# A change to a kernel

A Trainium2 kernel in raw Bass. Each change is traced through the code before it is run; then its result is given, and at the end why.

## The inputs

From the reference program:

~~~python
D_MODEL = 1024
BATCH = 1
SEQ = 128
DEPTH = 2
DEC_BATCH = 1
DEC_SEQ = 128
PAST_LEN = 128
GRID_W = 64
N_EVEN = (DEPTH + 1) // 2
N_ODD = DEPTH // 2
N_MOD = 6
EPS = 1e-6
H_A = 4
DH_A = 64
W_A = H_A * 2 * DH_A
Q_BLOCK = 128
ROPE_BASE = 10000.0
AXIS_FREQS = DH_A // 4
H_B = 4
DK_B = 128
DV_B = 128
W_B = H_B * DV_B
CONV_K = 5
DELTA_CHUNK = 64
IN_EVEN = 3 * W_A + 4 * W_B + 4 * H_B
W_C = D_MODEL
C_GROUPS = 4
C_CHUNK = 128
N_GROUPS = 4
E_PER_GROUP = 8
N_EXPERTS = N_GROUPS * E_PER_GROUP
TOP_K = 2
D_EXPERT = 256
kernel_name = "hybrid_diff_deltanet_gmlp_hmoe_prefix_step"
_drawn_inputs = setup_inputs
def setup_inputs(seed: int = 0) -> dict:
    key = jax.random.key(seed)
    ks = iter(jax.random.split(key, 40))
    nrm = lambda shape, s: jax.random.normal(next(ks), shape, jnp.float32) * s
    gain = lambda shape: 1.0 + nrm(shape, 0.1)
    d = D_MODEL
    return {
        "x_prompt": nrm((BATCH, SEQ, d), 1.0),
        "x_sample": nrm((DEC_BATCH, DEC_SEQ, d), 1.0),
        "cache_k": nrm((DEC_BATCH, N_EVEN, PAST_LEN, H_A, 2 * DH_A), 1.0),
        "cache_v": nrm((DEC_BATCH, N_EVEN, PAST_LEN, H_A, 2 * DH_A), 1.0),
        "state_fwd": nrm((DEC_BATCH, N_EVEN, H_B, DK_B, DV_B), 0.1),
        "state_bwd": nrm((DEC_BATCH, N_EVEN, H_B, DK_B, DV_B), 0.1),
        "c": nrm((DEC_BATCH, d), 1.0),
        "c_ctx": nrm((d,), 1.0),
        "norm_mix": gain((DEPTH, d)),
        "norm_ffn": gain((DEPTH, d)),
        "w_mod": nrm((DEPTH, d, N_MOD * d), d ** -0.5),
        "b_mod": nrm((DEPTH, N_MOD * d), 0.02),
        "w_in_even": nrm((N_EVEN, d, IN_EVEN), d ** -0.5),
        "conv_w": nrm((N_EVEN, CONV_K, 3 * W_B), CONV_K ** -0.5),
        "a_log": jnp.log(jax.random.uniform(next(ks), (N_EVEN, 2, H_B), jnp.float32, 1.0, 16.0)),
        "dt_bias": jnp.log(jnp.expm1(jax.random.uniform(next(ks), (N_EVEN, 2, H_B), jnp.float32, 0.001, 0.1))),
        "delta_norm": gain((N_EVEN, DV_B)),
        "lam_q": nrm((N_EVEN, 2, DH_A), 0.1),
        "lam_k": nrm((N_EVEN, 2, DH_A), 0.1),
        "subln": gain((N_EVEN, 2 * DH_A)),
        "w_out_even": nrm((N_EVEN, W_A + W_B, d), (W_A + W_B) ** -0.5),
        "w_in_odd": nrm((N_ODD, d, 2 * W_C), d ** -0.5),
        "sgu_ln_g": gain((N_ODD, W_C)),
        "sgu_ln_b": nrm((N_ODD, W_C), 0.02),
        "w_spatial": nrm((N_ODD, C_GROUPS, C_CHUNK, C_CHUNK), C_CHUNK ** -0.5),
        "b_spatial": 1.0 + nrm((N_ODD, C_GROUPS, C_CHUNK), 0.1),
        "w_out_odd": nrm((N_ODD, W_C, d), W_C ** -0.5),
        "w_router_group": nrm((DEPTH, d, N_GROUPS), d ** -0.5),
        "b_router_group": nrm((DEPTH, N_GROUPS), 0.01),
        "w_router_expert": nrm((DEPTH, d, N_EXPERTS), d ** -0.5),
        "b_router_expert": nrm((DEPTH, N_EXPERTS), 0.01),
        "w_exp_gate": nrm((DEPTH, N_EXPERTS, d, D_EXPERT), d ** -0.5),
        "w_exp_up": nrm((DEPTH, N_EXPERTS, d, D_EXPERT), d ** -0.5),
        "w_exp_down": nrm((DEPTH, N_EXPERTS, D_EXPERT, d), D_EXPERT ** -0.5),
        "final_norm": gain((d,)),
    }
def setup_inputs(seed=0):
    import zlib
    import numpy as np
    out = dict(_drawn_inputs(seed))
    spreads = {}
    factors = {'b_router_group': 4.215, 'sgu_ln_b': 2.808, 'b_router_expert': 2.669}
    for name, (base, spread) in spreads.items():
        noise = np.random.default_rng([zlib.crc32(name.encode()), seed]).standard_normal(out[name].shape)
        drawn = base * np.exp(spread * noise) if base else spread * noise
        out[name] = jnp.asarray(drawn.astype(out[name].dtype))
    for name, factor in factors.items():
        out[name] = (out[name] * factor).astype(out[name].dtype)
    return out
~~~

## The kernel

This version passes the check below. Parts that the changes do not touch are left out, as marked.

~~~python
import numpy as np
from contextlib import ExitStack
import concourse.bass as bass
from concourse import mybir
F32 = mybir.dt.float32
I32 = mybir.dt.int32
ALU = mybir.AluOpType
ACT = mybir.ActivationFunctionType
AX = mybir.AxisListType
P = 128
D = 1024
KT = D // P
NB = 2
T = NB * P
DEPTH = 2
N_MOD = 6
MT = N_MOD * KT
EPS = 1e-6
H = 4
DH = 64
WA = H * P
LAM_INIT = 0.8 - 0.6
CONV_K = 5
# ... lines 24 to 28 left out
PAIRS = NE // 2
LEVELS = 7
RING = 6
# ... lines 32 to 37 stand in the diff
C_SIN = C_COS + DH
# ... lines 39 to 43 left out
NC_COLS = C_LEV + 2 * LEVELS * P
# ... lines 45 to 49 left out
V_CONV = V_FIN + KT
V_DN = V_CONV + CONV_K * 3 * H
V_SUB = V_DN + 1
NV = V_SUB + 1
# ... lines 54 to 82 left out
class Semaphores:
    def __init__(self, sem):
# ... lines 85 to 93 left out
        self.a_fin = sem("a_fin")
        self.a_gelu = sem("a_gelu")
        self.a_gv = sem("a_gv")
        self.a_h = sem("a_h")
        self.a_hr = sem("a_hr")
        self.a_kd = sem("a_kd")
        self.a_l2 = sem("a_l2")
        self.a_lnr = sem("a_lnr")
        self.a_lx = sem("a_lx")
        self.a_mrow = sem("a_mrow")
        self.a_ors = sem("a_ors")
        self.a_osq = sem("a_osq")
# ... lines 106 to 109 left out
        self.a_rstd = sem("a_rstd")
        self.a_silu = sem("a_silu")
        self.a_silu_c = sem("a_silu_c")
        self.a_sq = sem("a_sq")
        self.a_sqc = sem("a_sqc")
        self.a_sqv = sem("a_sqv")
        self.a_st = sem("a_st")
        self.a_vn = sem("a_vn")
# ... lines 118 to 123 stand in the diff
        self.ld_levels = sem("ld_levels")
        self.ld_odd = sem("ld_odd")
        self.ld_router = sem("ld_router")
        self.ld_small = sem("ld_small")
        self.ld_state = sem("ld_state")
# ... lines 129 to 141 left out
        self.stored = sem("stored")
# ... lines 143 to 150 left out
        self.t_hr = sem("t_hr")
# ... lines 152 to 154 left out
        self.t_last = sem("t_last")
        self.t_ld = sem("t_ld")
        self.t_lg = sem("t_lg")
        self.t_lx = sem("t_lx")
        self.t_mod = sem("t_mod")
        self.t_ms = sem("t_ms")
        self.t_mx = sem("t_mx")
        self.t_o = sem("t_o")
# ... lines 163 to 169 left out
        self.t_u = sem("t_u")
        self.t_v = sem("t_v")
        self.t_vec = sem("t_vec")
        self.t_vn = sem("t_vn")
        self.t_wo = sem("t_wo")
        self.t_ws = sem("t_ws")
        self.t_x = sem("t_x")
        self.used = sem("used")
        self.v_a = sem("v_a")
# ... lines 179 to 181 left out
        self.v_cen = sem("v_cen")
        self.v_chain = sem("v_chain")
# ... lines 184 to 188 left out
        self.v_fin = sem("v_fin")
# ... lines 190 to 192 left out
        self.v_h = sem("v_h")
        self.v_hr = sem("v_hr")
        self.v_kd = sem("v_kd")
        self.v_l2 = sem("v_l2")
        self.v_last = sem("v_last")
# ... lines 198 to 200 left out
        self.v_mix = sem("v_mix")
        self.v_mixed = sem("v_mixed")
# ... lines 203 to 211 left out
        self.v_x = sem("v_x")
        self.v_xn = sem("v_xn")
        self.v_xt = sem("v_xt")
        self.v_y = sem("v_y")
# ... lines 216 to 223 left out
def build(nc, I, O):
    ctx = ExitStack()
    with ctx:
        def sem(name):
            return ctx.enter_context(nc.semaphore(name))
        S = Semaphores(sem)
# ... lines 230 to 234 left out
        xT = sb("xT", [P, KT, NB, P])
        hT = sb("hT", [P, KT, NB, P])
        const = sb("const", [P, NC_COLS])
        cols = sb("cols", [P, NV])
        condT = sb("condT", [P, NB, KT])
        modT = sb("modT", [P, DEPTH * MT, NB])
        mulA = sb("mulA", [P, 2 * DEPTH, KT, NB])
        rstd = sb("rstd", [P, T])
# ... lines 243 to 247 left out
        route_i = sb("route_i", [1, DEPTH, 16], I32)
# ... lines 249 to 254 stand in the diff
        epsc = const[:, C_EPS:C_EPS + 1]
        onec = const[:, C_EPS + 1:C_EPS + 2]
        def level(d, lev):
            o = C_LEV + (d * LEVELS + lev) * P
            return const[:, o:o + P]
        def part(at, shape):
            n = int(np.prod(shape))
            v = scratch[:, at:at + n]
            if len(shape) == 2:
                v = v.rearrange("p (a b) -> p a b", b=shape[1])
            elif len(shape) == 3:
                v = v.rearrange("p (a b c) -> p a b c", b=shape[1], c=shape[2])
            elif len(shape) == 4:
                v = v.rearrange("p (a b c d) -> p a b c d", b=shape[1], c=shape[2], d=shape[3])
            return v
        def bcast_mid(v, n):
            return v.unsqueeze(1).to_broadcast([P, n, v.shape[1]])
        def bcast_last(v, n):
            return v.unsqueeze(2).to_broadcast([P, v.shape[1], n])
        bank = [psum[:, b, :] for b in range(8)]
        def heads(v):
            return v.rearrange("p (h n) -> p h n", h=H)
# ... lines 277 to 292 left out
        sqx = part(E0 + 11872, (KT, T))
        osq = [part(E0 + 8288 + t * 2 * WA, (WA,)) for t in range(NB)]
        ors = [part(E0 + 8288 + t * 2 * WA + WA, (WA,)) for t in range(NB)]
        g_Lt = [part(E0 + g * 3072, (WA,)) for g in range(4)]
# ... lines 297 to 299 left out
        g_X = [part(E0 + g * 3072 + 2048, (WA,)) for g in range(4)]
        g_B = [part(E0 + g * 3072 + 2560, (WA,)) for g in range(4)]
        g_q = [None, None, part(E0 + 12288, (WA,)), part(E0 + 12800, (WA,))]
        S0 = hT[:, H:2 * H, :, :].rearrange("p h t n -> p (h t n)").rearrange("p (d x) -> p d x", d=2)
        uT = part(0, (KT, T))
        vtk = part(2048, (NB, D))
        sqo = part(4096, (KT, T))
        vsq = part(6144, (D,))
        lng = part(14200, (D,))
# ... lines 309 to 315 stand in the diff
        sg = part(3328, (FE,))
# ... lines 317 to 322 left out
        sqm = part(6400, (KT, T))
# ... lines 324 to 344 left out
        yrow = part(12000, (NB, D))
        sqf = part(14100, (KT, T))
# ... lines 347 to 365 left out
        lns = small[:, 466:468]
        lnr = small[:, 468:470]
# ... lines 368 to 379 left out
        for j in range(2):
# ... lines 381 to 387 stand in the diff
        moe_at.append(len(stream))
        stream += [("moe", 1)] * (3 * PAIRS)
        index = {s: n for n, s in enumerate(stream) if s[0] != "moe"}
# ... lines 391 to 396 left out
        def slot_kn(s):
            return ring[:, s, :].rearrange("p (k n) -> p k n", k=KT)
        def chunk_full(eng, name):
            c = index[name]
            eng.wait_ge(full[c % RING], 32 * (c // RING + 1))
            return c % RING
        block = ctx.enter_context(nc.Block())
        @block.sync
        def _(sp):
# ... lines 406 to 456 left out
            while c < len(stream):
# ... lines 458 to 470 left out
                dst = slot_kn(s)
# ... lines 472 to 482 stand in the diff
            def used(ins):
                ins.then_inc(S.used, 1)
# ... lines 485 to 489 left out
            for b in range(4):
                t, kh = b // 2, b % 2
# ... lines 492 to 513 left out
            pe.wait_ge(S.g_set, 1)
            mm(bank[7], zeros[:, 512:640], zeros[:, 0:512], start=True, stop=True)
            pe.wait_ge(S.a_silu_c, 1)
            for j in range(4):
# ... lines 518 to 535 stand in the diff
                used(last)
# ... lines 537 to 575 left out
            def scores(t):
                pe.wait_ge(S.a_at, 5)
                for hh in range(2 * H):
                    h, half = hh // 2, hh % 2
# ... lines 580 to 647 left out
            def kh(h, t):
                return convT[:, H + h, t, :]
# ... lines 650 to 684 left out
            for lev in range(1, LEVELS):
                for pair in range(2):
# ... lines 687 to 697 left out
                    for g in gs:
# ... lines 699 to 702 left out
                        for h in range(H):
                            q = slice(h * P, (h + 1) * P)
                            if lev < LEVELS - 1:
                                mm(bank[b + 1][:, q], g_DT[g][:, q], g_X[g][:, q], start=True, stop=True)
                            last = mm(bank[b + 2][:, q], g_X[g][:, q], g_DT[g][:, q], start=True, stop=True)
                        last.then_inc(S.t_ld, 1)
                if lev < 5:
# ... lines 710 to 721 stand in the diff
                pe.wait_ge(S.v_r, g + 1)
# ... lines 723 to 727 left out
            for t in range(NB):
                pe.wait_ge(S.a_vn, 2 * t + 2)
                for h in range(H):
                    q = slice(h * P, (h + 1) * P)
                    terms = []
                    for d in range(2):
# ... lines 734 to 742 stand in the diff
                        pe.wait_ge(S.v_kd, g + 1)
                        for h in range(H):
# ... lines 745 to 787 stand in the diff
                    if t == 1:
                        mm(bank[0][:, NE:2 * NE], ones, msk[:, 0, :], start=False, stop=True)
# ... lines 790 to 823 left out
            def moe_experts(l):
                n0 = l * PAIRS
# ... lines 826 to 831 stand in the diff
# ... lines 832 to 859 left out
            def moe_further(l):
# ... lines 861 to 885 left out
                mm(bank[0][:, 0:16], zeros[:, 512:640], zeros[:, 0:16], start=True, stop=True).then_inc(S.t_fin, 1)
            moe(0)
# ... lines 888 to 895 stand in the diff
                for m in range(4):
                    b = 2 * j + m // 2
                    for k in range(KT):
                        last = mm(bank[b][:, (m % 2) * T:(m % 2 + 1) * T], w[:, k, m * P:(m + 1) * P], hT[:, k, :, :],
                                  start=(k == 0), stop=(k == KT - 1))
# ... lines 901 to 943 stand in the diff
# ... lines 944 to 959 left out
            act.dma_start(brt[:, :, NG:], I["b_router_expert"].partition_broadcast(P)).then_inc(S.ld_router, 16)
            def inv_root(dst, src, scale, ev, n):
                A(dst, src, ACT.Ln, bias=epsc, scale=scale).then_inc(S.a_chain, 1)
                count[0] += 1
# ... lines 964 to 980 stand in the diff
                    act.wait_ge(S.t_mod, g)
                A(mrow, bank[7], ACT.Copy).then_inc(S.a_mrow, 1)
            act.wait_ge(S.v_cols, 1)
            A(condT[:, :, :].rearrange("p t k -> p (t k)"), cols[:, V_COND:V_COND + NB * KT], ACT.Silu).then_inc(S.a_silu_c, 1)
            for b in (2, 3):
                act.wait_ge(S.t_x, b + 1)
                A(xT[:, (b % 2) * 4:(b % 2) * 4 + 4, 1, :], heads(bank[1 + b]), ACT.Copy).then_inc(S.a_xt, 1)
# ... lines 988 to 994 stand in the diff
            act.wait_ge(S.g_set, 2)
            for u in (1, 3, 5):
                act.wait_ge(S.used, index[("in0", 3 + u // 2)] + 1)
# ... lines 998 to 1085 left out
            for g in range(2):
                act.wait_ge(S.t_st, g + 1)
                A(g_Lt[g], bank[3 if g == 0 else 1], ACT.Copy).then_inc(S.a_st, 1)
# ... lines 1089 to 1105 stand in the diff
                    act.wait_ge(S.t_hr, 4 * l + n + 1)
                    tokens_row(n, A).then_inc(S.a_hr, 1)
# ... lines 1108 to 1110 left out
                A(rs[:, 24:26], rs[:, 24:26], ACT.Exp).then_inc(S.a_rexp, 1)
# ... lines 1112 to 1118 stand in the diff
                A(yr[:, 0:4, :], bcast_mid(ones, 4), ACT.Copy, scale=0.0).then_inc(S.m_yr0, 1)
                act.wait_ge(S.m_gat, 2 * q0 + 2)
                A(xg[:, 4:8, :], heads(bank[0]), ACT.Copy).then_inc(S.m_xg1, 1)
# ... lines 1122 to 1133 left out
            def moe_further(l):
# ... lines 1135 to 1137 left out
                with act.If(n > 0):
                    with act.Fori(0, n) as i:
# ... lines 1140 to 1146 left out
                        A(yr[:, 0:4, :], heads(bank[1]), ACT.Copy).then_inc(f.f_act, 1)
                with act.Else():
                    act.nop()
# ... lines 1150 to 1163 stand in the diff
                    act.wait_ge(S.t_v, j + 1)
# ... lines 1165 to 1187 stand in the diff
            pool.memset(raw[:, :, :, 0:2].rearrange("p c t n -> p (c t) n"), 0.0)
            pool.memset(raw[:, :, :, P + 2:P + 4].rearrange("p c t n -> p (c t) n"), 0.0).then_inc(S.g_set, 1)
            pool.wait_ge(S.ld_levels, 16)
            for lev in range(1, LEVELS):
                for g in range(4):
                    if lev == 1:
                        pool.wait_ge(S.v_att, g + 1)
# ... lines 1195 to 1200 stand in the diff
            chain = [0]
            def link(ins):
                chain[0] += 1
                ins.then_inc(S.v_chain, 1)
                dve.wait_ge(S.v_chain, chain[0])
# ... lines 1206 to 1218 left out
            def gain(n, l, at, norm_col):
                V.scalar_tensor_tensor(mulA[:, n, :, :], modT[:, l * MT + at:l * MT + at + KT, :], 1.0,
                                       bcast_last(cols[:, norm_col:norm_col + KT], NB), ALU.add, ALU.mult).then_inc(S.v_a, 1)
# ... lines 1222 to 1237 stand in the diff
                V.tensor_copy(qkvt[:, 0, n * WA:(n + 1) * WA], bank[2 * n]).then_inc(S.v_qkv, 1)
            dve.wait_ge(S.g_set, 2)
# ... lines 1240 to 1257 left out
            for j in range(CONV_K):
                for ch in range(12):
# ... lines 1260 to 1263 left out
                    else:
                        dve.wait_ge(S.v_conv, 12 * (j - 1) + ch + 1)
                        ins = V.scalar_tensor_tensor(convT[:, ch, :, :], src, tap, convT[:, ch, :, :], ALU.mult, ALU.add)
# ... lines 1267 to 1365 left out
            for g in range(4):
# ... lines 1367 to 1369 left out
                else:
# ... lines 1371 to 1373 left out
                    V.tensor_tensor(heads(g_X[g]), heads(g_X[g]), bcast_last(beta[:, g * H:(g + 1) * H], P), ALU.mult).then_inc(S.v_r, 1)
            dve.wait_ge(S.a_kd, 1)
            for g in range(2):
# ... lines 1377 to 1392 stand in the diff
                        o = (m % 2) * T + t * P
# ... lines 1394 to 1403 stand in the diff
                gm, gcm, gs, pg = rs[:, 0:2], rs[:, 2:4], rs[:, 4:6], rs[:, 6:8]
# ... lines 1405 to 1432 left out
                for n in (1, 3):
# ... lines 1434 to 1440 stand in the diff
                dve.wait_ge(S.a_rexp, 2 * l + 2)
                w1, w2 = rs[:, 28:30], rs[:, 30:32]
                link(V.tensor_scalar(w1, rs[:, 24:26], 1.0, None, ALU.add))
# ... lines 1444 to 1470 left out
            def moe_experts(l):
                n0, q0 = l * PAIRS, l * (PAIRS + 1)
# ... lines 1473 to 1495 left out
            def moe_further(l):
# ... lines 1497 to 1499 left out
                with dve.If(n > 0):
# ... lines 1501 to 1529 left out
                    with dve.Fori(0, n) as i:
# ... lines 1531 to 1539 left out
                        V.tensor_copy(yr[:, 4:8, :], heads(bank[2])).then_inc(f.f_dve, 1)
                with dve.Else():
# ... lines 1542 to 1549 stand in the diff
            norm(3, 1, 0)
            for t in range(NB):
                dve.wait_ge(S.a_gv, 3 + t)
                link(V.tensor_reduce(lnm[:, t:t + 1], vtk[:, t, :], AX.X, ALU.add))
                link(V.tensor_scalar(lnm[:, t:t + 1], lnm[:, t:t + 1], 1.0 / D, None, ALU.mult))
                V.tensor_scalar(vtk[:, t, :], vtk[:, t, :], lnm[:, t:t + 1], None, ALU.subtract).then_inc(S.v_cen, 1)
            dve.wait_ge(S.a_lnr, 1)
            dve.wait_ge(S.ld_odd, 16 * 4)
# ... lines 1558 to 1580 stand in the diff
        "b_router_group", "w_router_expert", "b_router_expert", "w_exp_gate", "w_exp_up", "w_exp_down", "final_norm"]
_OUTS = {"y_prompt": (1, P, D), "y_sample": (1, P, D), "new_cache_k": (1, 1, P, H, P), "new_cache_v": (1, 1, P, H, P),
         "new_state_fwd": (1, 1, H, P, P), "new_state_bwd": (1, 1, H, P, P)}
def kernel(**inputs):
# ... lines 1585 to 1589 left out
    ins = {n[3:]: nc.dram_tensor(n, a.shape, mybir.dt.from_np(a.dtype), kind="ExternalInput").ap() for n, a in arrays.items()}
# ... lines 1591 to 1594 left out
~~~

## The check

Each version is built for the chip and then run in the instruction-level simulator with its race detector on. The run must end, and the outputs must be finite and agree with the reference within bounds. A version can fail by a data race, a semaphore race, a deadlock, NaN or inf, wrong values, a read of memory that it has not written, or a refusal by the build. The simulator fills memory that was never written with NaN and refuses most reads of bytes that still belong to an earlier tile.

## Change 1, to the kernel above

~~~diff
--- before.py
+++ after.py
@@ -32,6 +32,8 @@
 SLOT = 4096
 BIG = 1e30
 OVF = 8
+SQ0 = [None, 0, 1, 5, 9, 13]
+MS0 = [None, 0, 1, 3, 4, 6]
 C_ID, C_ONE, C_TRI = 0, P, 2 * P
 C_SLOT = C_TRI + 2 * P
 C_COS = C_SLOT + CAP
@@ -118,6 +120,7 @@
         self.a_ws = sem("a_ws")
         self.a_xt = sem("a_xt")
         self.g_bm = sem("g_bm")
+        self.g_s0 = sem("g_s0")
         self.g_set = sem("g_set")
         self.ld_attn = sem("ld_attn")
         self.ld_const = sem("ld_const")
@@ -249,6 +252,7 @@
         scratch = sb("scratch", [P, 19552])
         zeros = sb("zeros", [32, 640], mybir.dt.bfloat16)
         psum = ctx.enter_context(nc.psum_tensor("psum", [P, 8, 512], F32))
+        HR = [1, 4, 6, 7]
         ident = const[:, C_ID:C_ID + P]
         ones = const[:, C_ONE:C_ONE + P]
         tri = [const[:, C_TRI + d * P:C_TRI + d * P + P] for d in range(2)]
@@ -309,7 +313,7 @@
         lnb = part(15224, (D,))
         wsp = part(16248, (4, P))
         wsT = part(16760, (4, P))
-        bsp = scratch[0:1, 17272:17784]
+        bsp = part(17272, (4, P))
         hrow = part(0, (NB, KT, P))
         xg = part(2048, (KT, 2 * CAP))
         hid = part(3072, (FE,))
@@ -381,7 +385,7 @@
             put("out0", j)
         moe_at = [len(stream)]
         stream += [("moe", 0)] * (3 * PAIRS)
-        for j in range(4):
+        for j in (2, 3, 0, 1):
             put("in1", j)
         for j in range(2):
             put("out1", j)
@@ -472,11 +476,11 @@
                 load(c, s, [(dst[:, 0:4], src[:, 0:4]), (dst[:, 4:8], src[:, 4:8])])
                 c += 1
             y = [O["y_prompt"][0], O["y_sample"][0]]
-            for t in range(NB):
-                sp.wait_ge(S.v_fin, t + 1)
-                sp.wait_ge(S.a_fin, t + 1)
-                sp.dma_start(y[t], yrow[:, t, :]).then_inc(S.stored, 16)
-            sp.wait_ge(S.stored, 16 * 6)
+            for half in range(2):
+                for t in range(NB):
+                    sp.wait_ge([S.v_fin, S.a_fin][t], half + 1)
+                    sp.dma_start(y[t][:, half * 512:half * 512 + 512], yrow[:, t, half * 512:half * 512 + 512]).then_inc(S.stored, 16)
+            sp.wait_ge(S.stored, 16 * 8)
         @block.tensor
         def _(pe):
             mm = nc.tensor.matmul
@@ -518,18 +522,31 @@
                 mod_chunk(0, j)
             mod_turn(0)
             def mean_square(n, sq, b):
-                pe.wait_ge(S.a_sq, n)
                 for k in range(KT):
+                    if n == 1:
+                        if k == 0:
+                            pe.wait_ge(S.a_sq, 1)
+                    elif k % 2 == 0:
+                        pe.wait_ge(S.a_sq, SQ0[n] + k // 2 + 1)
                     last = mm(bank[b][:, 0:T], ones, sq[:, k, :], start=(k == 0), stop=(k == KT - 1))
                 last.then_inc(S.t_ms, 1)
+            def mean_square_of(n, sq, b, t):
+                for k in range(KT):
+                    if k % 4 == 0:
+                        pe.wait_ge(S.a_sq, SQ0[n] + 2 * t + k // 4 + 1)
+                    last = mm(bank[b][:, t * P:(t + 1) * P], ones, sq[:, k, t * P:(t + 1) * P], start=(k == 0), stop=(k == KT - 1))
+                last.then_inc(S.t_ms, 1)
+            def h_ready(n, i):
+                pe.wait_ge(S.v_h, 2 * (n - 1) + i + 1)
+                pe.wait_ge(S.a_h, 2 * (n - 1) + i + 1)
             mean_square(1, sqx, 5)
-            pe.wait_ge(S.v_h, 1)
-            pe.wait_ge(S.a_h, 1)
             for n in range(3):
                 s = chunk_full(pe, ("in0", n))
                 w = slot_kn(s)
                 for t in range(NB):
                     for k in range(KT):
+                        if n == 0 and t == 0 and k % 4 == 0:
+                            h_ready(1, k // 4)
                         last = mm(bank[2 * n + t], hT[:, k, t, :], w[:, k, :], start=(k == 0), stop=(k == KT - 1))
                     if t == 0:
                         last.then_inc(S.t_qkv, 1)
@@ -710,12 +727,12 @@
                     mod_chunk(1, 7 + lev)
                 elif lev == 5:
                     mod_turn(5)
-            pe.wait_ge(S.ld_state, 32)
+            pe.wait_ge(S.g_s0, 2)
             pe.wait_ge(S.v_lv, 24)
             for g in (2, 3):
                 for h in range(H):
                     q = slice(h * P, (h + 1) * P)
-                    last = mm(bank[3 * (g % 2)][:, q], kh(h, 1), S0[:, g % 2, q], start=True, stop=True)
+                    last = mm(bank[3 * (g % 2)][:, q], kh(h, 1), g_Lt[g][:, q], start=True, stop=True)
                 last.then_inc(S.t_ks, 1)
             VB = [1, 4, 2, 5]
             for g in range(4):
@@ -734,9 +751,9 @@
                         g = 2 * t + d
                         terms.append((g_B[g][:, q], g_att[g][:, q]))
                         if t == 1:
-                            terms.append((S0[:, d, q], g_q[g][:, q]))
+                            terms.append((g_Lt[g][:, q], g_q[g][:, q]))
                     for n, (a, b) in enumerate(terms):
-                        last = mm(bank[6 if t == 0 else 0][:, q], a, b, start=(n == 0), stop=(n == len(terms) - 1))
+                        last = mm(bank[6 + t][:, q], a, b, start=(n == 0), stop=(n == len(terms) - 1))
                 last.then_inc(S.t_o, 1)
                 if t == 0:
                     for g in range(2):
@@ -745,43 +762,42 @@
                             q = slice(h * P, (h + 1) * P)
                             last = mm(bank[3 if g == 0 else 1][:, q], g_D[g][:, q], g_B[g][:, q], start=True, stop=True)
                         last.then_inc(S.t_st, 1)
-            for t in range(NB):
                 pe.wait_ge(S.a_osq, NB + t + 1)
                 mm(bank[4 + t], ones, g_X[t], start=True, stop=True).then_inc(S.t_os, 1)
-            def project_out(name, ready, need):
-                pe.wait_ge(ready, need)
-                for m in range(KT):
-                    if m % 4 == 0:
-                        s = chunk_full(pe, (name, m // 4))
-                        w = slot_kn(s)
-                    for k in range(KT):
-                        last = mm(bank[m // 2][:, (m % 2) * T:(m % 2 + 1) * T], w[:, k, (m % 4) * P:(m % 4 + 1) * P],
-                                  hT[:, k, :, :], start=(k == 0), stop=(k == KT - 1))
-                    if m % 4 == 3:
-                        used(last)
-                    elif m % 2 == 1:
-                        last.then_inc(S.t_wo, 1)
-            project_out("out0", S.v_mixed, 4)
+            def project_out(l, name, ready, need):
+                w = [None, None]
+                for t in range(NB):
+                    pe.wait_ge(ready, need[t])
+                    for m in range(KT):
+                        if t == 0 and m % 4 == 0:
+                            w[m // 4] = slot_kn(chunk_full(pe, (name, m // 4)))
+                        for k in range(KT):
+                            last = mm(bank[2 * t + m // 4][:, (m % 4) * P:(m % 4 + 1) * P],
+                                      w[m // 4][:, k, (m % 4) * P:(m % 4 + 1) * P],
+                                      hT[:, k, t, :], start=(k == 0), stop=(k == KT - 1))
+                        if m % 4 == 3:
+                            if t == 1:
+                                used(last)
+                            else:
+                                last.then_inc(S.t_wo, 1)
+                        if t == 1 and m == 3:
+                            mean_square_of(2 * l + 2, sqm, 5, 0)
+            project_out(0, "out0", S.v_mixed, (3, 4))
             def moe(l):
-                mean_square(2 * l + 2, sqm, 5)
-                pe.wait_ge(S.v_h, 2 * l + 2)
-                pe.wait_ge(S.a_h, 2 * l + 2)
+                n = 2 * l + 2
                 pe.wait_ge(S.ld_router, 16 * 6)
                 for t in range(NB):
+                    if t == 1:
+                        mean_square_of(n, sqm, 5, 1)
+                    h_ready(n, t)
                     for k in range(KT):
                         last = mm(bank[0][:, t * 36:t * 36 + 36], hT[:, k, t, :], wrt[:, l, k, :],
                                   start=(k == 0), stop=(k == KT - 1))
-                last.then_inc(S.t_lg, 1)
-                for n in range(4):
-                    t, half = n // 2, n % 2
-                    if n == 3:
-                        pe.wait_ge(S.a_hr, 2 * l + 1)
-                    for k in range(4):
-                        last = nc.tensor.transpose(bank[1 + n % 3][:, k * P:(k + 1) * P], hT[:, half * 4 + k, t, :], ident)
-                    last.then_inc(S.t_hr, 1)
-                pe.wait_ge(S.g_set, 2)
-                for b in range(4):
-                    last = mm(bank[4 + b], zeros[:, 512:640], zeros[:, 0:512], start=True, stop=True, skip_group_check=True)
+                    last.then_inc(S.t_lg, 1)
+                    for half in range(2):
+                        for k in range(4):
+                            last = nc.tensor.transpose(bank[HR[2 * t + half]][:, k * P:(k + 1) * P], hT[:, half * 4 + k, t, :], ident)
+                        last.then_inc(S.t_hr, 1)
                 pe.wait_ge(S.v_mask, l + 1)
                 for t in range(NB):
                     mm(bank[0][:, t * NE:(t + 1) * NE], tri[0], msk[:, t, :], start=True, stop=(t == 0))
@@ -826,6 +842,8 @@
                 q0 = l * (PAIRS + 1)
                 pe.wait_ge(S.a_hr, 2 * l + 2)
                 pe.wait_ge(S.v_hr, 2 * l + 2)
+                for b in range(4):
+                    mm(bank[4 + b], zeros[:, 512:640], zeros[:, 0:512], start=True, stop=True, skip_group_check=True)
                 pe.wait_ge(S.v_pos, l + 1)
                 pe.wait_ge(S.m_p, 2 * q0 + 1)
                 gather(0, 3, S.m_gat)
@@ -888,8 +906,17 @@
             moe_experts(0)
             moe_further(0)
             mean_square(3, sqo, 1)
-            pe.wait_ge(S.v_h, 3)
-            pe.wait_ge(S.a_h, 3)
+            for j in range(2):
+                s = chunk_full(pe, ("in1", 2 + j))
+                w = slot_kn(s)
+                for t in range(NB):
+                    for k in range(KT):
+                        if j == 0 and t == 0 and k % 4 == 0:
+                            h_ready(3, k // 4)
+                        last = mm(bank[4 + 2 * j + t], hT[:, k, t, :], w[:, k, :], start=(k == 0), stop=(k == KT - 1))
+                    if t == 0:
+                        last.then_inc(S.t_v, 1)
+                used(last)
             for j in range(2):
                 s = chunk_full(pe, ("in1", j))
                 w = slot_kn(s)
@@ -901,43 +928,31 @@
                     if m == 1:
                         last.then_inc(S.t_u, 1)
                 used(last)
-            pe.wait_ge(S.v_y, 1)
-            for j in range(2):
-                s = chunk_full(pe, ("in1", 2 + j))
-                w = slot_kn(s)
-                for t in range(NB):
-                    for k in range(KT):
-                        last = mm(bank[4 + 2 * j + t], hT[:, k, t, :], w[:, k, :], start=(k == 0), stop=(k == KT - 1))
-                    if t == 0:
-                        last.then_inc(S.t_v, 1)
-                used(last)
             pe.wait_ge(S.ld_odd, 16 * 4)
-            pe.wait_ge(S.a_gelu, 1)
+            pe.wait_ge(S.a_gv, 4)
             for g in range(4):
-                last = nc.tensor.transpose(bank[0][:, g * P:(g + 1) * P], wsp[:, g, :], ident)
+                last = nc.tensor.transpose(bank[4][:, g * P:(g + 1) * P], wsp[:, g, :], ident)
             last.then_inc(S.t_ws, 1)
             pe.wait_ge(S.a_ws, 1)
-            pe.wait_ge(S.a_gelu, 4)
             for t in range(NB):
                 pe.wait_ge(S.v_ln, t + 1)
                 for m in range(KT):
-                    g = m // 2
-                    o = bank[2 * t + m // 4][:, (m % 4) * P:(m % 4 + 1) * P]
-                    mm(o, vtk[:, t, m * P:(m + 1) * P], wsT[:, g, :], start=True, stop=False)
-                    last = mm(o, const[0:1, C_ONE:C_ONE + P], bsp[:, g * P:(g + 1) * P], start=False, stop=True)
+                    last = mm(bank[4 + 2 * t + m // 4][:, (m % 4) * P:(m % 4 + 1) * P],
+                              vtk[:, t, m * P:(m + 1) * P], wsT[:, m // 2, :], start=True, stop=True)
                     if m % 4 == 3:
                         last.then_inc(S.t_mx, 1)
-            project_out("out1", S.v_mix, 4)
+            pe.wait_ge(S.a_gelu, 4)
+            project_out(1, "out1", S.v_mix, (2, 4))
             moe(1)
             moe_experts(1)
             moe_further(1)
             mean_square(5, sqf, 1)
-            pe.wait_ge(S.v_last, 1)
-            for n in range(4):
-                t, half = n // 2, n % 2
-                for k in range(4):
-                    last = nc.tensor.transpose(bank[2 + n][:, k * P:(k + 1) * P], hT[:, half * 4 + k, t, :], ident)
-                last.then_inc(S.t_last, 1)
+            for half in range(2):
+                pe.wait_ge(S.v_last, half + 1)
+                for t in range(NB):
+                    for k in range(4):
+                        last = nc.tensor.transpose(bank[2 + 2 * t + half][:, k * P:(k + 1) * P], hT[:, half * 4 + k, t, :], ident)
+                    last.then_inc(S.t_last, 1)
         @block.scalar
         def _(act):
             A = nc.scalar.activation
@@ -964,17 +979,21 @@
                 act.wait_ge(S.a_chain, count[0])
                 A(dst, dst, ACT.Exp, scale=-0.5).then_inc(ev, 1)
             count = [0]
-            def norm(n, sq, b, l, shift):
-                A(sq.rearrange("p k n -> p (k n)"), xT[:, :, :, :].rearrange("p k t n -> p (k t n)"), ACT.Square).then_inc(S.a_sq, 1)
-                act.wait_ge(S.t_ms, n)
-                inv_root(rstd[:, :], bank[b][:, 0:T], 1.0 / D, S.a_rstd, n)
-                if l is None:
-                    return
-                act.wait_ge(S.v_xn, n)
-                for k in range(KT):
-                    last = A(hT[:, k, 1, :], hT[:, k, 1, :], ACT.Identity, scale=mulA[:, n - 1, k, 1:2],
-                             bias=modT[:, l * MT + shift + k, 1:2])
+            def squares(n, sq, k0, k1, t0, t1):
+                A(sq[:, k0:k1, t0 * P:t1 * P], xT[:, k0:k1, t0:t1, :].rearrange("p k t n -> p k (t n)"), ACT.Square).then_inc(S.a_sq, 1)
+            def modulate(n, l, shift, k0, k1, t):
+                for k in range(k0, k1):
+                    last = A(hT[:, k, t, :], hT[:, k, t, :], ACT.Identity, scale=mulA[:, n - 1, k, t:t + 1],
+                             bias=modT[:, l * MT + shift + k, t:t + 1])
                 last.then_inc(S.a_h, 1)
+            def root_mean(n, b, t0, t1):
+                act.wait_ge(S.t_ms, MS0[n] + (t0 if n in (2, 4) else 0) + 1)
+                inv_root(rstd[:, t0 * P:t1 * P], bank[b][:, t0 * P:t1 * P], 1.0 / D, S.a_rstd, 0)
+            def norm(n, b, l, shift):
+                root_mean(n, b, 0, NB)
+                for half in range(2):
+                    act.wait_ge(S.v_xn, 2 * (n - 1) + half + 1)
+                    modulate(n, l, shift, 4 * half, 4 * half + 4, 1)
             def mod_row(g):
                 act.wait_ge(S.used, index[("mod", g // 3, 4 * (g % 3) + 3)] + 1)
                 if g > 0:
@@ -988,7 +1007,8 @@
             mod_row(0)
             act.wait_ge(S.a_xt, 2)
             act.wait_ge(S.v_xt, 2)
-            norm(1, sqx, 5, 0, 0)
+            squares(1, sqx, 0, KT, 0, NB)
+            norm(1, 5, 0, 0)
             for n in range(3):
                 act.wait_ge(S.used, index[("in0", n)] + 1)
                 A(qkvt[:, 1, n * WA:(n + 1) * WA], bank[2 * n + 1], ACT.Copy).then_inc(S.a_qkv, 1)
@@ -1089,17 +1109,24 @@
                 act.wait_ge(S.a_st, g + 1)
                 out = [O["new_state_fwd"], O["new_state_bwd"]][g]
                 act.dma_start(out[0, 0].rearrange("h k v -> k h v"), heads(g_Lt[g])).then_inc(S.stored, 16)
-            act.wait_ge(S.t_o, 4)
-            A(g_X[1], bank[0], ACT.Square).then_inc(S.a_osq, 1)
             for t in range(NB):
+                if t == 1:
+                    act.wait_ge(S.t_o, 4)
+                    A(g_X[1], bank[7], ACT.Square).then_inc(S.a_osq, 1)
                 act.wait_ge(S.t_os, NB + t + 1)
                 inv_root(g_X[2 + t], bank[4 + t], 1.0 / P, S.a_ors, NB + t + 1)
             def moe(l):
-                act.wait_ge(S.v_x, l + 1)
-                norm(2 * l + 2, sqm, 5, l, 3 * KT)
+                n = 2 * l + 2
+                for t in range(NB):
+                    for half in range(2):
+                        act.wait_ge(S.v_x, 4 * l + 2 * t + half + 1)
+                        squares(n, sqm, 4 * half, 4 * half + 4, t, t + 1)
+                    root_mean(n, 5, t, t + 1)
+                    act.wait_ge(S.v_xn, 2 * (n - 1) + t + 1)
+                    modulate(n, l, 3 * KT, 4, KT, t)
                 if l == 0:
                     act.dma_start(wsp[:, :, :], I["w_spatial"][0].rearrange("g p q -> p g q")).then_inc(S.ld_odd, 16)
-                    act.dma_start(bsp, I["b_spatial"].rearrange("a g p -> a (g p)")).then_inc(S.ld_odd, 16)
+                    act.dma_start(bsp, I["b_spatial"][0].partition_broadcast(P)).then_inc(S.ld_odd, 16)
                     act.dma_start(lng, I["sgu_ln_g"][0].partition_broadcast(P)).then_inc(S.ld_odd, 16)
                     act.dma_start(lnb, I["sgu_ln_b"][0].partition_broadcast(P)).then_inc(S.ld_odd, 16)
                 for n in (0, 2):
@@ -1112,7 +1139,7 @@
             def tokens_row(n, op):
                 t, half = n // 2, n % 2
                 return op(hrow[:, t, :, half * 64:half * 64 + 64],
-                          bank[1 + n % 3].rearrange("p (a k) -> p k a", k=KT), ACT.Copy)
+                          bank[HR[n]].rearrange("p (a k) -> p k a", k=KT), ACT.Copy)
             def moe_experts(l):
                 n0, q0 = l * PAIRS, l * (PAIRS + 1)
                 act.wait_ge(S.g_set, 2)
@@ -1150,14 +1177,21 @@
             moe(0)
             moe_experts(0)
             moe_further(0)
-            act.wait_ge(S.v_y, 1)
-            norm(3, sqo, 1, 1, 0)
-            for b in range(4):
-                if b % 2 == 0:
-                    act.wait_ge(S.t_u, b // 2 + 1)
-                else:
-                    act.wait_ge(S.used, index[("in1", b // 2)] + 1)
-                A(uT[:, 2 * b:2 * b + 2, :].rearrange("p k n -> p (k n)"), bank[b], ACT.Gelu_apprx_tanh).then_inc(S.a_gelu, 1)
+            def stream_squares(n, sq):
+                for b in range(4):
+                    act.wait_ge(S.v_y, SQ_Y[n] + b + 1)
+                    squares(n, sq, 2 * b, 2 * b + 2, 0, NB)
+            SQ_Y = {3: 0, 5: 4}
+            def layer_norm_scale():
+                for t in range(NB):
+                    act.wait_ge(S.v_cen, t + 1)
+                    if t == 1:
+                        act.wait_ge(S.a_sqv, 1)
+                    A(vsq, vtk[:, t, :], ACT.Square, accum_out=lns[:, t:t + 1]).then_inc(S.a_sqv, 1)
+                act.wait_ge(S.a_sqv, 2)
+                inv_root(lnr, lns, 1.0 / D, S.a_lnr, 1)
+            stream_squares(3, sqo)
+            norm(3, 1, 1, 0)
             for n in range(4):
                 j, t = n // 2, n % 2
                 if t == 0:
@@ -1165,23 +1199,24 @@
                 else:
                     act.wait_ge(S.used, index[("in1", 2 + j)] + 1)
                 A(vtk[:, t, j * 512:(j + 1) * 512], bank[4 + n], ACT.Gelu_apprx_tanh).then_inc(S.a_gv, 1)
+            for b in range(4):
+                if b % 2 == 0:
+                    act.wait_ge(S.t_u, b // 2 + 1)
+                else:
+                    act.wait_ge(S.used, index[("in1", b // 2)] + 1)
+                A(uT[:, 2 * b:2 * b + 2, :].rearrange("p k n -> p (k n)"), bank[b], ACT.Gelu_apprx_tanh).then_inc(S.a_gelu, 1)
+                if b == 1:
+                    layer_norm_scale()
             act.wait_ge(S.t_ws, 1)
-            A(wsT[:, :, :].rearrange("p g n -> p (g n)"), bank[0], ACT.Copy).then_inc(S.a_ws, 1)
-            for t in range(NB):
-                act.wait_ge(S.v_cen, t + 1)
-                if t == 1:
-                    act.wait_ge(S.a_sqv, 1)
-                A(vsq, vtk[:, t, :], ACT.Square, accum_out=lns[:, t:t + 1]).then_inc(S.a_sqv, 1)
-            act.wait_ge(S.a_sqv, 2)
-            inv_root(lnr, lns, 1.0 / D, S.a_lnr, 1)
+            A(wsT[:, :, :].rearrange("p g n -> p (g n)"), bank[4], ACT.Copy).then_inc(S.a_ws, 1)
             moe(1)
             moe_experts(1)
             moe_further(1)
-            act.wait_ge(S.v_y, 2)
-            norm(5, sqf, 1, None, 0)
-            for n in (1, 3):
-                act.wait_ge(S.t_last, n + 1)
-                A(yrow[:, n // 2, 512:1024], bank[2 + n], ACT.Copy).then_inc(S.a_fin, 1)
+            stream_squares(5, sqf)
+            root_mean(5, 1, 0, NB)
+            for half in range(2):
+                act.wait_ge(S.t_last, 2 * half + 2)
+                A(yrow[:, 1, 512 * half:512 * half + 512], bank[4 + half], ACT.Copy).then_inc(S.a_fin, 1)
         @block.gpsimd
         def _(pool):
             pool.memset(zeros[:, :], 0.0).then_inc(S.g_set, 1)
@@ -1195,6 +1230,10 @@
                     else:
                         pool.wait_ge(S.t_lx, (lev - 2) * 4 + g + 1)
                     nc.gpsimd.tensor_tensor(heads(g_B[g]), heads(g_Lt[g]), bcast_mid(level(g % 2, lev), H), ALU.mult).then_inc(S.g_bm, 1)
+            pool.wait_ge(S.ld_state, 32)
+            pool.wait_ge(S.g_bm, 4 * (LEVELS - 1))
+            for d in range(2):
+                pool.tensor_copy(g_Lt[2 + d], S0[:, d, :]).then_inc(S.g_s0, 1)
         @block.vector
         def _(dve):
             V = nc.vector
@@ -1222,16 +1261,21 @@
             modulation(0)
             dve.wait_ge(S.v_mod, 1)
             gain(0, 0, KT, V_NMIX)
+            def modulate(n, l, shift, k0, k1, t):
+                for k in range(k0, k1):
+                    last = V.tensor_scalar(hT[:, k, t, :], hT[:, k, t, :], mulA[:, n - 1, k, t:t + 1],
+                                           modT[:, l * MT + shift + k, t:t + 1], ALU.mult, ALU.add)
+                last.then_inc(S.v_h, 1)
             def norm(n, l, shift):
-                dve.wait_ge(S.a_rstd, n)
-                V.tensor_tensor(hT[:, :, :, :].rearrange("p k t n -> p k (t n)"), xT[:, :, :, :].rearrange("p k t n -> p k (t n)"),
-                                bcast_mid(rstd[:, :], KT), ALU.mult).then_inc(S.v_xn, 1)
-                dve.wait_ge(S.v_xn, n)
+                dve.wait_ge(S.a_rstd, MS0[n] + 1)
                 dve.wait_ge(S.v_a, 1 if n == 1 else 4)
-                for k in range(KT):
-                    last = V.tensor_scalar(hT[:, k, 0, :], hT[:, k, 0, :], mulA[:, n - 1, k, 0:1],
-                                           modT[:, l * MT + shift + k, 0:1], ALU.mult, ALU.add)
-                last.then_inc(S.v_h, 1)
+                for half in range(2):
+                    k = 4 * half
+                    V.tensor_tensor(hT[:, k:k + 4, :, :].rearrange("p k t n -> p k (t n)"),
+                                    xT[:, k:k + 4, :, :].rearrange("p k t n -> p k (t n)"),
+                                    bcast_mid(rstd[:, :], 4), ALU.mult).then_inc(S.v_xn, 1)
+                    dve.wait_ge(S.v_xn, 2 * (n - 1) + half + 1)
+                    modulate(n, l, shift, k, k + 4, 0)
             norm(1, 0, 0)
             for n in range(3):
                 dve.wait_ge(S.t_qkv, n + 1)
@@ -1377,16 +1421,18 @@
                 V.tensor_tensor(heads(g_D[g]), heads(ktok), bcast_last(ekd[:, g * H:(g + 1) * H], P), ALU.mult).then_inc(S.v_kd, 1)
             for t in range(NB):
                 dve.wait_ge(S.a_ors, NB + t + 1)
-                link(V.scalar_tensor_tensor(g_X[t], bank[6 if t == 0 else 0], cols[:, V_DN:V_DN + 1], g_X[2 + t], ALU.mult, ALU.mult))
+                link(V.scalar_tensor_tensor(g_X[t], bank[6 + t], cols[:, V_DN:V_DN + 1], g_X[2 + t], ALU.mult, ALU.mult))
                 V.tensor_tensor(hT[:, H:2 * H, t, :], heads(g_X[t]), gateT[:, :, t, :], ALU.mult).then_inc(S.v_mixed, 1)
-            def residual(name, l, n0):
-                for b in range(4):
-                    if b % 2 == 0:
-                        dve.wait_ge(S.t_wo, n0 + b // 2 + 1)
+            def residual(name, l, t):
+                for half in range(2):
+                    if t == 0:
+                        dve.wait_ge(S.t_wo, 2 * l + half + 1)
                     else:
-                        dve.wait_ge(S.used, index[(name, b // 2)] + 1)
-                    last = add_scaled(bank[b], b, l * MT + 2 * KT)
-                last.then_inc(S.v_x, 1)
+                        dve.wait_ge(S.used, index[(name, half)] + 1)
+                    for m in range(4 * half, 4 * half + 4):
+                        last = V.scalar_tensor_tensor(xT[:, m, t, :], bank[2 * t + half][:, (m % 4) * P:(m % 4 + 1) * P],
+                                                      modT[:, l * MT + 2 * KT + m, t:t + 1], xT[:, m, t, :], ALU.mult, ALU.add)
+                    last.then_inc(S.v_x, 1)
             def add_scaled(src, b, at):
                 for m in (2 * b, 2 * b + 1):
                     for t in range(NB):
@@ -1394,10 +1440,16 @@
                         ins = V.scalar_tensor_tensor(xT[:, m, t, :], src[:, o:o + P], modT[:, at + m, t:t + 1],
                                                      xT[:, m, t, :], ALU.mult, ALU.add)
                 return ins
-            residual("out0", 0, 0)
             def moe(l):
-                norm(2 * l + 2, l, 3 * KT)
-                dve.wait_ge(S.t_lg, l + 1)
+                n = 2 * l + 2
+                for t in range(NB):
+                    residual(["out0", "out1"][l], l, t)
+                    dve.wait_ge(S.a_rstd, MS0[n] + t + 1)
+                    dve.wait_ge(S.v_a, 4)
+                    V.tensor_tensor(hT[:, :, t, :], xT[:, :, t, :], bcast_mid(rstd[:, t * P:(t + 1) * P], KT), ALU.mult).then_inc(S.v_xn, 1)
+                    dve.wait_ge(S.v_xn, 2 * (n - 1) + t + 1)
+                    modulate(n, l, 3 * KT, 0, 4, t)
+                dve.wait_ge(S.t_lg, 2 * l + 2)
                 dve.wait_ge(S.stored, 16 * 4)
                 link(V.tensor_tensor(lg, bank[0][:, 0:72].rearrange("p (t n) -> p t n", t=2),
                                      brt[:, l, :].unsqueeze(1).to_broadcast([P, 2, 36]), ALU.add))
@@ -1434,7 +1486,7 @@
                     dve.wait_ge(S.t_hr, 4 * l + n + 1)
                     t, half = n // 2, n % 2
                     V.tensor_copy(hrow[:, t, :, half * 64:half * 64 + 64],
-                                  bank[1 + n % 3].rearrange("p (a k) -> p k a", k=KT)).then_inc(S.v_hr, 1)
+                                  bank[HR[n]].rearrange("p (a k) -> p k a", k=KT)).then_inc(S.v_hr, 1)
                 dve.wait_ge(S.a_rexp, 2 * l + 1)
                 link(V.tensor_reduce(gs, ge, AX.X, ALU.add))
                 link(V.reciprocal(pg, gs))
@@ -1542,8 +1594,7 @@
                     dve.nop()
                 dve.wait_ge(S.t_fin, l + 1)
                 for b in range(4):
-                    last = add_scaled(bank[4 + b], b, l * MT + 5 * KT)
-                last.then_inc(S.v_y, 1)
+                    add_scaled(bank[4 + b], b, l * MT + 5 * KT).then_inc(S.v_y, 1)
             moe(0)
             moe_experts(0)
             moe_further(0)
@@ -1558,23 +1609,26 @@
             for t in range(NB):
                 link(V.scalar_tensor_tensor(vtk[:, t, :], vtk[:, t, :], lnr[:, t:t + 1], lng, ALU.mult, ALU.mult))
                 V.tensor_tensor(vtk[:, t, :], vtk[:, t, :], lnb, ALU.add).then_inc(S.v_ln, 1)
+            dve.wait_ge(S.a_gelu, 4)
             for n in range(4):
                 t, half = n // 2, n % 2
                 dve.wait_ge(S.t_mx, n + 1)
-                V.tensor_tensor(hT[:, 4 * half:4 * half + 4, t, :], heads(bank[n]),
-                                uT[:, 4 * half:4 * half + 4, t * P:(t + 1) * P], ALU.mult).then_inc(S.v_mix, 1)
-            residual("out1", 1, 2)
+                out = hT[:, 4 * half:4 * half + 4, t, :]
+                link(V.tensor_tensor(out.rearrange("p (g c) n -> p g c n", c=2), bank[4 + n].rearrange("p (g c n) -> p g c n", g=2, c=2),
+                                     bsp[:, 2 * half:2 * half + 2, :].unsqueeze(2).to_broadcast([P, 2, 2, P]), ALU.add))
+                V.tensor_tensor(out, out, uT[:, 4 * half:4 * half + 4, t * P:(t + 1) * P], ALU.mult).then_inc(S.v_mix, 1)
             moe(1)
             moe_experts(1)
             moe_further(1)
-            dve.wait_ge(S.a_rstd, 5)
+            dve.wait_ge(S.a_rstd, MS0[5] + 1)
             for k in range(KT):
                 last = V.scalar_tensor_tensor(hT[:, k, :, :].rearrange("p t n -> p (t n)"), xT[:, k, :, :].rearrange("p t n -> p (t n)"),
                                               cols[:, V_FIN + k:V_FIN + k + 1], rstd[:, :], ALU.mult, ALU.mult)
-            last.then_inc(S.v_last, 1)
-            for t in range(NB):
-                dve.wait_ge(S.t_last, 2 * t + 1)
-                V.tensor_copy(yrow[:, t, 0:512], bank[2 + 2 * t]).then_inc(S.v_fin, 1)
+                if k % 4 == 3:
+                    last.then_inc(S.v_last, 1)
+            for half in range(2):
+                dve.wait_ge(S.t_last, 2 * half + 1)
+                V.tensor_copy(yrow[:, 0, 512 * half:512 * half + 512], bank[2 + half]).then_inc(S.v_fin, 1)
 _INS = ["x_prompt", "x_sample", "cache_k", "cache_v", "state_fwd", "state_bwd", "c", "c_ctx", "norm_mix", "norm_ffn",
         "w_mod", "b_mod", "w_in_even", "conv_w", "a_log", "dt_bias", "delta_norm", "lam_q", "lam_k", "subln",
         "w_out_even", "w_in_odd", "sgu_ln_g", "sgu_ln_b", "w_spatial", "b_spatial", "w_out_odd", "w_router_group",
~~~

### Trace

1. Hunks in order.
- Tables `SQ0`, `MS0`; semaphore `g_s0`; `HR = [1, 4, 6, 7]`.
- `bsp` becomes 128 partitions at columns 17272..17784.
- Stream order of "in1" becomes 2,3,0,1.
- Output stores split in four; final `stored` is 128.
- PE: split mean squares and `h_ready`; S0 read from `g_Lt[2+d]`; second delta output moves from bank 0 to bank 7; `t_os` moves into the t loop; `project_out` becomes token-major; router and transposes run per t; the zero matmuls move; in1 v precedes u; the spatial bias leaves PE; final transposes go by half.
- ACT, Pool and DVE get the matching pieces.

2. Counts. `a_sq` increments: n=1 one, n=2 four (2..5), n=3 four (6..9), n=4 four (10..13), n=5 four (14..17). `SQ0` gives 0,1,5,9,13, which agrees. `t_ms` and `a_rstd`: 1; 2,3; 4; 5,6; 7. `MS0` gives 0,1,3,4,6, and DVE waits 1, 2/3, 4, 5/6, 7. `v_xn`, `v_h`, `a_h`: two per n for n=1..4, matching `2 * (n - 1) + i + 1`. `v_x`: four per layer. `v_y`: four per layer, with `SQ_Y` 0 and 4. `t_wo` and `t_lg`: two per layer, waited as `2 * l + half + 1` and `2 * l + 2`. All close.

3. S0 copy. `pool.tensor_copy(g_Lt[2 + d], S0[:, d, :])` is SBUF to SBUF, 512 columns, legal on GpSimd. Does it overwrite a `g_Lt` still being read? Pool's own readers end at `g_bm` 24, which it waits for; the last level also follows `t_lx` 20. Does S0 arrive first? `ld_state` 32 is waited for. PE waits `g_s0` 2 before the first read. Is hT overwritten before the copy? DVE writes `hT[:, H:2H, 0]` after `a_ors` 3, behind `t_os`, behind PE's `g_s0` wait. ACT's state copies go to `g_Lt[0]` and `g_Lt[1]`, so g=2,3 survive until t=1. Other readers of `g_Lt`, if any, sit in omitted lines at or before the levels.

4. Moving `t_os` inside the loop. At t=0 PE issues `t_o`, both `t_st`, then waits `a_osq` 3. Can ACT need something later? ACT's state copies need `t_st` 1 and 2, already issued. ACT then waits `t_os` 3, and only afterwards `t_o` 4. No cycle. Bank 4 held v for g=1 (`VB`), and PE waited `a_vn` 2 at t=0. Bank 5 held g=3, covered by `a_vn` 4. ACT's early write of `g_X[2]` follows `t_os` 3, after the PE products on `g_X` in program order; matmuls complete in order. The t=1 terms use `g_B`, `g_att`, `g_Lt` and `g_q`, not `g_X`.

5. Bank 7 for the second output. Its mod contents are copied to `mrow` before `mod_turn(5)` can finish. The bank that `mod_turn` writes is in omitted lines; levels use banks up to 5, and 7 is the mod accumulator. If `mod_turn` writes 7, the DVE read has to precede; DVE's later `v_r` and the ACT copies lie between. No printed line shows a conflict. ACT and DVE both read bank 7: DVE waits `a_ors` 4, after ACT's square.

6. `project_out(0)`. t=0 waits `v_mixed` 3: two from attention plus delta t=0. It writes banks 0 and 1. Bank 0 last held the `t_ks` products, read before `v_r`. Bank 1 held state g=1, copied by ACT before `a_osq` 4, which PE has waited for. t=1 waits `v_mixed` 4, then writes banks 2 and 3. `mean_square_of(2, sqm, 5, 0)` after m=3 writes bank 5; ACT's reading of bank 5 ended with `a_ors` 4, which precedes `v_mixed` 4.
Is there a deadlock? PE waits `a_sq` 2,3; ACT needs `v_x` 1,2; DVE needs `t_wo` 1,2, issued at t=0. DVE then waits `a_rstd` 2 before residual t=1, and PE supplies `t_ms` 2 with no further wait. It closes. `used` is still raised in the order chunk 0, chunk 1.

7. Is `sqm` (6400..8448) over live data? The `sqx` extent bounds E0 at 5632 or less. At E0=5632 the stored `g_Lt[0]` is 5632..6144 and `g_Lt[1]` is 8704..9216, outside `sqm`. `g_X` and `g_B` reads finish before `v_x`, since both mixing products precede residual t=0 on DVE.

8. hT under the token split. DVE rewrites `hT[:, :, 0, :]` after `t_wo` 2, when PE's t=0 reads are done; PE is then reading t=1. `hT[:, :, 1, :]` is rewritten after `used` for out chunk 1. DVE modulates k 0..3 and ACT k 4..7, both after `v_xn`; they are disjoint. PE waits both.

9. Bank 5 for t=1. Can PE write it while ACT reads t=0? PE waits the `a_sq` of t=1, which ACT issues after `root_mean` of t=0, whose Ln is awaited by `a_chain`. `start` clears bits, not data, as the Trainium skill's PSUM page states. Closed.

10. `HR` banks 1, 4, 6, 7. Bank 1 is free after residual half 1, bank 4 after ACT's `a_ors`, banks 6 and 7 after DVE's mixing (for l=1, after `v_mix`). All precede `h_ready`. The zero matmuls into 4..7 now follow `a_hr` and `v_hr`, covering copies from banks 1 and 6 by ACT and 4 and 7 by DVE. `zeros` was already ordered by PE's `g_set` 1 wait, so dropping `g_set` 2 loses nothing there.

11. Odd layer. v goes to banks 4..7 after `h_ready(3, 0)`, and `v_h` 5 follows all `add_scaled` reads of those banks. u goes to banks 0..3; bank 1's mean square was read before `a_rstd` 4. ACT does v Gelus, two u Gelus, `layer_norm_scale`, then two more. `v_cen` needs only `a_gv` 3,4, and PE never waits for a u Gelu before finishing u, so no cycle. The `wsp` transpose uses bank 4 after `a_gv` 4; mixing overwrites it after `a_ws`.

12. Bias. The broadcast load fills [P,4,128]; the four `ld_odd` transfers still total 64, and DVE waits 64 earlier. m = 4*half + 2*g + c uses group m//2 = 2*half + g, equal to `bsp[:, 2 * half:2 * half + 2, :]` with c broadcast. Bank `4 + n` with n=2t+half matches PE. Is the four-axis operand legal? It is a partition dim plus three free dims, and the skill's Vector pages give `s3s3d3_tt` three 3-D patterns; one PSUM input is allowed. `link` orders the in-place multiply, and `a_gelu` 4 covers uT.

13. `project_out(1)` waits `a_gelu` 4 for banks 0..3, then `v_mix` 2 and 4. Bank 5's mixing result is read before `v_mix` 2.

14. End. `stream_squares` reads xT pairs after each `v_y`. `t_last` is 1 (half 0, t 0), 2 (half 0, t 1), 3, 4: DVE waits 1,3 on banks 2,3 and ACT waits 2,4 on banks 4,5. Stores 4+4 give 128.

15. Every printed dependency closes. The riskiest new access is DVE's earlier overwrite of hT where S0 lies, closed by `pe.wait_ge(S.g_s0, 2)`. The remaining doubts are the unseen bank of `mod_turn` and the three-free-dim operand. The forecast is a pass.

Verdict before the run: it passes the check (chance of passing: 80 in 100).

### Result

The version passed the check.

## Why change 1 passed

A near version failed with a data race:

~~~text
PsumBankConflict: PSUM bank conflict (core 0): DVE READ(psum) and the earlier PE WRITE(psum) both use PSUM bank 0, partitions 0-31, and nothing orders them: the earlier instruction is PE instruction #1529 and engine DVE is only synchronized with PE instructions through #1515.
Prior Instruction I-2182 :  PE Matmult out=[dt.float32@psum_set+128:[[4096, 128], [1, 128]]] in=[dt.float32@hT_set+1280:[[2048, 128], [1, 128]], dt.float32@ring_set+6784:[[24576, 128], [1, 128]]] start_tensor_calc=False stop_tensor_calc=False tile_size=(128, 128) tile_position=(0, 0) 
[cut]
~~~

From that version to this one:

~~~diff
--- before.py
+++ after.py
@@ -754,5 +754,5 @@
                             terms.append((g_Lt[g][:, q], g_q[g][:, q]))
                     for n, (a, b) in enumerate(terms):
-                        last = mm(bank[6 if t == 0 else 0][:, q], a, b, start=(n == 0), stop=(n == len(terms) - 1))
+                        last = mm(bank[6 + t][:, q], a, b, start=(n == 0), stop=(n == len(terms) - 1))
                 last.then_inc(S.t_o, 1)
                 if t == 0:
@@ -1113,5 +1113,5 @@
                 if t == 1:
                     act.wait_ge(S.t_o, 4)
-                    A(g_X[1], bank[0], ACT.Square).then_inc(S.a_osq, 1)
+                    A(g_X[1], bank[7], ACT.Square).then_inc(S.a_osq, 1)
                 act.wait_ge(S.t_os, NB + t + 1)
                 inv_root(g_X[2 + t], bank[4 + t], 1.0 / P, S.a_ors, NB + t + 1)
@@ -1422,5 +1422,5 @@
             for t in range(NB):
                 dve.wait_ge(S.a_ors, NB + t + 1)
-                link(V.scalar_tensor_tensor(g_X[t], bank[6 if t == 0 else 0], cols[:, V_DN:V_DN + 1], g_X[2 + t], ALU.mult, ALU.mult))
+                link(V.scalar_tensor_tensor(g_X[t], bank[6 + t], cols[:, V_DN:V_DN + 1], g_X[2 + t], ALU.mult, ALU.mult))
                 V.tensor_tensor(hT[:, H:2 * H, t, :], heads(g_X[t]), gateT[:, :, t, :], ALU.mult).then_inc(S.v_mixed, 1)
             def residual(name, l, t):
~~~

The easiest break was `project_out`'s early start. Its t=0 half now begins at `v_mixed` 3 and writes banks 0 and 1, while DVE's t=1 step still reads the second delta output. The line that keeps this right is `last = mm(bank[6 + t][:, q], a, b, ...)`. With the matching ACT and DVE reads of bank 7, no delta reader is left in bank 0.

The near version kept `6 if t == 0 else 0`. Its message names a DVE READ and an earlier PE WRITE in bank 0. The write is at `psum_set+128` with `hT_set+1280`: row block m=1, k=5, t=0, so it is the first token half of `project_out`. The read is cut off; the only DVE line that the repair changes is `V.scalar_tensor_tensor(g_X[t], bank[6 if t == 0 else 0], ...)` at t=1. That read precedes `v_mixed` 4, but PE waits only for 3. ACT's square of bank 0 was ordered, since PE waits `a_osq` 4.

The kernel before the change also used bank 0, and was protected by `project_out("out0", S.v_mixed, 4)`.

The deciding rule comes from the message and the Trainium skill's PSUM page: two engines on one bank and quadrant need an ordering. No chip was run.

The trace in hindsight. Step 6 decides it: "Bank 0 last held the `t_ks` products" is true only because the t=1 delta output went to bank 7. The trace records that move in steps 1 and 5 but never says that bank 0 would race at `v_mixed` 3, and step 15 ranks the `S0` overwrite of hT as riskiest instead. Step 7 tests one value of E0, which is left out, so its clearance of the stored `g_Lt` tiles is a guess. Steps 3, 5 and 6 also lean on left-out lines: other `g_Lt` readers, `mod_turn`'s bank, attention's two `v_mixed`. The pass settles, for the simulator, `mod_turn`'s bank and the operand with three free dims.

To carry over. When a PE stage is split so that its first half starts on a smaller semaphore count, list every PSUM bank which that half writes and check that each other engine's last access to it is covered by that smaller count or by another wait that PE makes before the write.
